# A change to a kernel

A Trainium2 kernel in raw Bass. Each change is traced through the code before it is run; then its result is given, and at the end why.

## The inputs

From the reference program:

~~~python
D_MODEL = 1024
BATCH = 1
SEQ = 512
DEPTH = 1
DEC_BATCH = 8
DEC_SEQ = 1
PAST_LEN = 2048
PAGE_SIZE = 128
ATT_HEADS = 8
ATT_HEAD_DIM = 64
ATT_WIDTH = ATT_HEADS * ATT_HEAD_DIM
MOBA_BLOCK = 256
MOBA_TOPK = 3
ATT_QUERY_CHUNK = 64
M_HEADS = 4
M_WIDTH = D_MODEL
M_V_DIM = M_WIDTH // M_HEADS
M_QK_DIM = M_V_DIM // 2
M_QK_WIDTH = M_HEADS * M_QK_DIM
M_CONV = 4
M_CHUNK = 64
NORM_EPS = 1e-6
NEG_SCORE = -1e30
COLUMN_WIDTHS = (ATT_WIDTH, ATT_WIDTH, ATT_WIDTH, ATT_WIDTH, 2 * M_QK_WIDTH, M_WIDTH, M_WIDTH, M_WIDTH,
                 2 * M_HEADS, D_MODEL, D_MODEL)
kernel_name = "moba_mlstm_gated_parallel_decoder_step"
F32 = jnp.float32
_drawn_inputs = setup_inputs
def setup_inputs(seed: int = 0) -> dict:
    key = jax.random.key(seed)
    ks = jax.random.split(key, 24)
    n_pages = PAST_LEN // PAGE_SIZE
    n_phys = (DEC_BATCH * n_pages * 5) // 4
    d_in = sum(COLUMN_WIDTHS)
    def nrm(k, shape, s=1.0):
        return s * jax.random.normal(k, shape, F32)
    page_table = jax.random.permutation(ks[0], n_phys)[:DEC_BATCH * n_pages]
    page_table = page_table.reshape(DEC_BATCH, n_pages).astype(jnp.int32)
    b_if = jnp.concatenate([nrm(ks[1], (DEPTH, M_HEADS), 0.1),
                            jnp.linspace(3.0, 6.0, M_HEADS, dtype=F32)[None] + nrm(ks[2], (DEPTH, M_HEADS), 0.1)],
                           axis=-1)
    return {
        "x_prompt": nrm(ks[3], (BATCH, SEQ, D_MODEL)),
        "x_sample": nrm(ks[4], (DEC_BATCH, DEC_SEQ, D_MODEL)),
        "cache_k": nrm(ks[5], (DEPTH, n_phys, PAGE_SIZE, ATT_HEADS, ATT_HEAD_DIM)),
        "cache_v": nrm(ks[6], (DEPTH, n_phys, PAGE_SIZE, ATT_HEADS, ATT_HEAD_DIM)),
        "state_C": nrm(ks[7], (DEPTH, DEC_BATCH, M_HEADS, M_V_DIM, M_QK_DIM)),
        "state_n": nrm(ks[8], (DEPTH, DEC_BATCH, M_HEADS, M_QK_DIM)),
        "state_m": nrm(ks[9], (DEPTH, DEC_BATCH, M_HEADS), 0.5),
        "state_conv": nrm(ks[10], (DEPTH, DEC_BATCH, M_CONV - 1, 2 * M_QK_WIDTH)),
        "page_table": page_table,
        "c_prompt": nrm(ks[11], (BATCH, D_MODEL)),
        "c_sample": nrm(ks[12], (DEC_BATCH, D_MODEL)),
        "w_ada": nrm(ks[13], (DEPTH, D_MODEL, 3 * D_MODEL), 0.5 * D_MODEL ** -0.5),
        "b_ada": nrm(ks[14], (DEPTH, 3 * D_MODEL), 0.02),
        "norm_g": 1.0 + nrm(ks[15], (DEPTH, D_MODEL), 0.05),
        "w_in": nrm(ks[16], (DEPTH, D_MODEL, d_in), D_MODEL ** -0.5),
        "b_if": b_if,
        "w_conv": nrm(ks[17], (DEPTH, M_CONV, 2 * M_QK_WIDTH), M_CONV ** -0.5),
        "b_conv": nrm(ks[18], (DEPTH, 2 * M_QK_WIDTH), 0.02),
        "m_norm_g": 1.0 + nrm(ks[19], (DEPTH, M_WIDTH), 0.05),
        "w_att": nrm(ks[20], (DEPTH, ATT_WIDTH, D_MODEL), ATT_WIDTH ** -0.5),
        "w_mlstm": nrm(ks[21], (DEPTH, M_WIDTH, D_MODEL), M_WIDTH ** -0.5),
        "w_out": nrm(ks[22], (DEPTH, D_MODEL, D_MODEL), D_MODEL ** -0.5),
        "final_g": 1.0 + nrm(ks[23], (D_MODEL,), 0.05),
    }
def setup_inputs(seed=0):
    import zlib
    import numpy as np
    out = dict(_drawn_inputs(seed))
    spreads = {}
    factors = {'cache_k': 8.0, 'cache_v': 8.0, 'm_norm_g': 8.0}
    for name, (base, spread) in spreads.items():
        noise = np.random.default_rng([zlib.crc32(name.encode()), seed]).standard_normal(out[name].shape)
        drawn = base * np.exp(spread * noise) if base else spread * noise
        out[name] = __import__('jax').numpy.asarray(drawn.astype(out[name].dtype))
    for name, factor in factors.items():
        out[name] = (out[name] * factor).astype(out[name].dtype)
    return out
~~~

## The kernel

This version passes the check below. Parts that the changes do not touch are left out, as marked.

~~~python
from contextlib import ExitStack
import concourse.bass as bass
from concourse import mybir
ALU = mybir.AluOpType
ACT = mybir.ActivationFunctionType
F32 = mybir.dt.float32
F32R = mybir.dt.float32r
I32 = mybir.dt.int32
AX = mybir.AxisListType.X
P = 128
D = 1024
KT = D // P
T = 512
TT = T // P
B = 8
NT = T + B
HALF = NT // 2
AH, DH = 8, 64
AW = AH * DH
# ... lines 20 to 55 left out
def decoder_step(nc, I, O):
# ... lines 57 to 69 left out
    with ExitStack() as ctx:
# ... lines 71 to 73 left out
        def sem(name):
            assert name not in names
            names.add(name)
            return ctx.enter_context(nc.semaphore(name))
        ps = ctx.enter_context(nc.psum_tensor("ps", [P, 8, 512], F32))
# ... lines 79 to 82 left out
        ident = sb("ident", [P, P])
        ones = sb("ones", [P, P])
# ... lines 85 to 88 left out
        earlier = sb("earlier", [B, NBLK, NBLK])
        headsel = sb("headsel", [P, 2, P])
        groupsum = sb("groupsum", [P, 9])
        own_head = sb("own_head", [P, AH])
# ... lines 93 to 97 left out
        hH = sb("hH", [P, KT, NT], F32R)
        hL = sb("hL", [P, KT, NT], F32R)
# ... lines 100 to 216 left out
        selfp = sb("selfp", [P, B, AH])
        yaS = sb("yaS", [P, PAIRS, B])
        tS = sb("tS", [P, PAIRS, B])
        bsum = sb("bsum", [B, AH, NBLK])
        cmpA = scr[0:B, 0:512].rearrange("p (h n m) -> p h n m", h=AH, n=NBLK)
        cmpB = scr[0:B, 512:1024].rearrange("p (h n m) -> p h n m", h=AH, n=NBLK)
        pen = sb("pen", [B, AH * NBLK])
        pend = scr[0:B, 1024:1536].rearrange("p (b n) -> p b n", b=B)
        mxA = sb("mxA", [P, B * AH])
        mx64 = sb("mx64", [B * AH, 1])
        dg64 = sb("dg64", [B * AH, B * AH])
# ... lines 228 to 277 left out
        sel_pe, sel_dve, sel_act, mx_read = sem("sel_pe"), sem("sel_dve"), sem("sel_act"), sem("mx_read")
        vsum_rdy, ys_mm, ys_ev, selm_rdy, mb_mm, w_exp, w_rdy, wsc_rdy = (
            sem(n) for n in ("vsum_rdy", "ys_mm", "ys_ev", "selm_rdy", "mb_mm", "w_exp", "w_rdy", "wsc_rdy"))
        cv_rdy, sg_rdy, st_mm, vt_mm, vt_ev, mpt_rdy, kt_mm, kw_rdy = (
            sem(n) for n in ("cv_rdy", "sg_rdy", "st_mm", "vt_mm", "vt_ev", "mpt_rdy", "kt_mm", "kw_rdy"))
# ... lines 283 to 300 left out
        def _(sp):
# ... lines 302 to 307 left out
            def value_pages(s, h, first):
                if first and s < KV_SLOTS:
# ... lines 310 to 313 left out
            def step(pages, s, first):
                for i in range(STEP_PAGES):
                    number = sp.value_load(ptab[0:1, bass.ds(first + i, 1)], min_val=0, max_val=n_phys - 1)
# ... lines 317 to 432 left out
        def _(pe):
            mm = nc.tensor.matmul
            tr = nc.tensor.transpose
            def ztile(j, n, xH, xL, ks=KT, part_ready=None, pages_of=None, parts=(0, 1), beside=None):
                s = j % 2
                for half in parts:
                    if half == 0:
                        pe.wait_ge(z_free, n + 1)
                    pe.wait_ge(lo_done, 2 * n + 9 + half)
                    for k in range(half * ks // 2, (half + 1) * ks // 2):
                        if part_ready:
                            pe.wait_ge(part_ready, 2 + k + (half if part_ready is h_lo else 1))
                        for w, xs_ in ((wH, (xH, xL)), (wL, (xH,))):
                            for x in xs_:
                                for a in range(2):
                                    last = mm(ps[:, 2 * s + a, 0:HALF], w[:, s, k, :], x[:, k, a * HALF:(a + 1) * HALF],
                                              start=(k == 0 and w is wH and x is xH), stop=(k == ks - 1 and w is wL))
                        if beside:
                            beside((k,))
                    if half == 0:
                        last.then_inc(z_half, 1)
                if pages_of is not None:
                    last = page_sums(pages_of, 2 * s + 1, HALF)
                if 1 in parts:
                    last.then_inc(z_done, 1)
            def page_sums(h, bank, col):
                pe.wait_ge(vsum_rdy, 2 * h)
                for e in range(2):
                    for c in range(PAIRS):
                        at = col + PAIRS * e + c
                        last = mm(ps[:, bank, at:at + 1], vacc[e][:, c * P:(c + 1) * P], ones[:, 0:1], start=True, stop=True)
# ... lines 464 to 468 left out
            for k in range(KT):
                last = tr(ps[:, 4, 9 * k:9 * k + 9], cN[:, k * P:(k + 1) * P], ident[0:9, 0:9])
            last.then_inc(t_x, 1)
            pe.wait_ge(c_T, 1)
            def modulation(i, bank):
                pe.wait_ge(ld_ada[i % 2], 16 * (i // 2 + 1))
                for k in range(KT):
                    g = k % 4
                    last = mm(ps[32 * g:32 * g + 32, bank, :], (hS if i == W_Q else cT)[:, k, :], ada[:, i % 2, k, :],
                              start=(k < 4), stop=(k >= 4))
                last.then_inc(ada_used, 1)
            def mod_turn(count, slot, bank, col):
                pe.wait_ge(ada_ev, count)
                for j in range(4):
                    last = mm(ps[:, bank, col + 9 * j:col + 9 * j + 9], modp[:, slot, j * P:(j + 1) * P], groupsum[:, :],
                              start=True, stop=True)
                last.then_inc(t_mod, 1)
            def prompt_turn(ks):
                for k in ks:
# ... lines 488 to 491 left out
                    for j in range(TT):
                        last = tr(ps[:, 4 + k % 4, j * P:(j + 1) * P], xt[:, j, k * P:(k + 1) * P], ident[:, :])
# ... lines 494 to 500 left out
            tr(ps[:, 3, P:P + V_ROWS], vrow, ident[0:V_ROWS, 0:V_ROWS]).then_inc(t_x, 1)
            pe.wait_ge(xT_act, 1)
            for k in range(KT):
                last = tr(ps[:, 4, B * k:B * k + B], xsN[:, k * P:(k + 1) * P], ident[0:B, 0:B])
# ... lines 505 to 511 left out
            ztile(0, T_ATT, hH, hL, part_ready=h_lo, parts=(0,))
# ... lines 513 to 517 left out
            for k in range(KT):
                last = tr(ps[:, 6, 24 * k:24 * k + 24], stC[:, k * P:(k + 1) * P], ident[0:24, 0:24])
            last.then_inc(t_x, 1)
            mod_turn(4, 1, 7, 36)
            ztile(1, T_ATT + 1, hH, hL, parts=(0,))
# ... lines 523 to 525 left out
            def gate_logits(ks):
                for k in ks:
                    for x in (hH, hL):
                        for bank, cols in ((4, slice(0, T // 2)), (5, slice(T // 2, NT))):
                            last = mm(ps[0:4 * MH, bank, 0:cols.stop - cols.start], wif2[:, k, :], x[:, k, cols],
# ... lines 531 to 535 left out
            def qk(e, t):
# ... lines 537 to 539 left out
                for q, b, c in (((2, 5, 0), (0, 5, 384), (1, 6, 0), (3, 4, 0)),
# ... lines 541 to 545 left out
                    last = mm(ps[:, b, c:c + (q + 1) * P], qT[r, q * P:(q + 1) * P], kT[r, 0:(q + 1) * P],
                              start=True, stop=True)
                last.then_inc(qk_done, 1)
            def ptrans(e):
                for k, b, c in ((0, 4, 0), (1, 5, 0), (3, 5, 384), (2, 6, 0)):
                    for q in range(k, TT):
                        last = tr(ps[:, b, c + (q - k) * P:c + (q - k + 1) * P], prA[:, e, q, k * P:(k + 1) * P],
                                  ident[:, :])
                last.then_inc(pt_mm, 1)
            def pv(e):
                for k in range(TT):
                    last = mm(ps[DH * e:DH * e + DH, 7, k * P:T], vN[:, k, DH * e:DH * e + DH], pT[:, k, k * P:T],
                              start=(k == 0), stop=(k == TT - 1))
                return last
            def query_copy(e, t, bank):
                pe.wait_ge(selc_rdy, 2 * t + e + 1)
                mm(ps[:, bank, :], selc[:, e, :], qsr[:, 0:AW], start=True, stop=False)
                mm(ps[:, bank, :], selc[:, e, :], qsr[:, AW:2 * AW], start=False, stop=True).then_inc(qbc_mm, 1)
            def attention(t, before):
                n = T_ATT + 4 * t
                if before:
                    ztile(0, n, hH, hL)
                else:
                    ztile(0, n, hH, hL, part_ready=h_lo, parts=(1,), beside=gate_logits)
                if before:
                    pe.wait_ge(pnorm, 2 * t)
                    ptrans(1)
                    ztile(1, n + 1, hH, hL)
                else:
                    pe.wait_ge(qp_ev, 1)
                    pe.wait_ge(st_ev, 1)
                    mm(ps[0:B, 6, :], groupsum[:, 0:B], modp[:, 0, :], start=True, stop=True).then_inc(q_mm, 1)
                    pe.wait_ge(consts, 3)
                    pe.wait_ge(gt_ev, 1)
                    for j in range(TT + 1):
                        tok = slice(j * P, min((j + 1) * P, NT))
                        last = mm(ps[0:tok.stop - tok.start, 5, 8 * j:8 * j + 8], gT[:, tok], pairsum[:, :],
                                  start=True, stop=True)
                    last.then_inc(g_mm, 1)
                    ztile(1, n + 1, hH, hL, parts=(1,))
                    pe.wait_ge(q_lo, 1)
                pe.wait_ge(pt_ev, 2 * t + 1)
                query_copy(0, t, 4)
                if before:
                    pv(1).then_inc(pv_done, 1)
                else:
                    pe.wait_ge(g_dve, 3)
                    for j in range(TT):
                        last = mm(ps[:, 7, MH * j:MH * j + MH], upper[:, :], lf[:, j, :], start=True, stop=(j == 0))
                        for i in range(j):
                            last = mm(ps[:, 7, MH * j:MH * j + MH], ones[:, :], lf[:, i, :], start=False,
                                      stop=(i == j - 1))
                    last.then_inc(g_pe, 1)
                pe.wait_ge(z_free, n + 4)
                qk(0, t)
                ztile(2, n + 2, hH, hL, parts=(0, 1) if before else (0,))
                if not before:
                    pe.wait_ge(g_dve, 4)
                    for j in range(TT):
                        last = tr(ps[0:MH, 7, j * P:(j + 1) * P], ec[:, j, :], ident[:, :])
                    last.then_inc(g_pe, 1)
                    ztile(2, n + 2, hH, hL, parts=(1,))
                    pe.wait_ge(g_dve, 5)
                    for j in range(TT):
                        last = tr(ps[:, 7, MH * j:MH * j + MH], MR[:, j * P:(j + 1) * P], ident[0:MH, 0:MH])
                    last.then_inc(g_pe, 1)
                    ztile(3, n + 3, hH, hL, parts=(0,))
                    pe.wait_ge(g_dve, 6)
                pe.wait_ge(ya_done, t + 1)
                for j in range(TT):
                    last = tr(ps[:, 7, j * P:(j + 1) * P], kT[:, j * P:(j + 1) * P], ident[:, :])
                last.then_inc(kn_mm, 1)
                ztile(3, n + 3, hH, hL, parts=(0, 1) if before else (1,))
                pe.wait_ge(kn_ev, t + 1)
                pe.wait_ge(z_free, n + 5)
                for j in range(TT):
                    last = tr(ps[:, 7, j * P:(j + 1) * P], vT[:, j * P:(j + 1) * P], ident[:, :])
                last.then_inc(vn_mm, 1)
                pe.wait_ge(pnorm, 2 * t + 1)
                ptrans(0)
                pe.wait_ge(vn_ev, t + 1)
                query_copy(1, t, 7)
                qk(1, t)
                pe.wait_ge(qbc_rdy, 2 * t + 2)
                pv(0)
            attention(0, False)
            with pe.Fori(0, PAIRS - 1) as t:
                attention(t + 1, True)
            def spread_max(h):
                pe.wait_ge(selm_rdy, h + 1)
                pe.wait_ge(c_ev, h + 1)
                mm(ps[:, 7, :], selm, MR[:, :], start=True, stop=True).then_inc(mb_mm, 1)
            def mlstm(h, first):
                n = T_ML + 8 * h
                if not first:
                    ztile(0, n, hH, hL)
                    ztile(1, n + 1, hH, hL)
                    spread_max(h)
                    ztile(2, n + 2, hH, hL)
                    ztile(3, n + 3, hH, hL)
                    pe.wait_ge(hn_ev, 2 * h + 1)
                pe.wait_ge(sg_rdy, 2 * h + 2)
                pe.wait_ge(ym_done, h + 1)
                for k, b, c in ((0, 4, 0), (1, 5, 0), (3, 5, 384), (2, 6, 0)):
                    if first and b == 6:
                        pe.wait_ge(mod_rdy, 5)
                    last = mm(ps[:, b, c:c + T - k * P], qkc[:, 1, k * P:(k + 1) * P], qkc[:, 0, k * P:T],
# ... lines 653 to 668 stand in the diff
                        last = tr(ps[:, 7, j * P:(j + 1) * P], mvT[:, u, j * P:(j + 1) * P], ident[:, :])
# ... lines 670 to 687 stand in the diff
                    for k in range(q + 1):
                        last = mm(ps[:, 4 + q, 0:MV + 1], wt[:, k, (q - k) * P:(q - k + 1) * P], v1[:, k, :],
                                  start=(k == 0), stop=(k == q))
                last.then_inc(pv_mm, 1)
                if not first:
                    ztile(2, n + 6, hH, hL)
                ztile(3, n + 7, hH, hL, pages_of=None if first else h)
                pe.wait_ge(hn_ev, 2 * h + 3)
                for u in range(3):
                    for j in range(TT):
                        if u < 2:
                            last = mm(ps[:, 7, u * P:(u + 1) * P], v1[:, j, u * P:(u + 1) * P], kw[:, j, :],
                                      start=(j == 0), stop=(j == TT - 1))
                        else:
                            last = mm(ps[0:1, 7, 2 * P:3 * P], ones[:, 0:1], kw[:, j, :],
                                      start=(j == 0), stop=(j == TT - 1))
                last.then_inc(cc_mm, 1)
                for u in range(2):
                    for j in range(TT):
                        last = tr(ps[:, 4 + u, j * P:(j + 1) * P], hn[:, j, u * P:(u + 1) * P], ident[:, :])
                last.then_inc(ht_mm, 1)
            ztile(0, T_ML, hH, hL)
            pe.wait_ge(pnorm, 2 * PAIRS)
            ptrans(1)
            ztile(1, T_ML + 1, hH, hL)
            pe.wait_ge(pt_ev, 2 * PAIRS + 1)
            pv(1).then_inc(pv_done, 1)
            ztile(2, T_ML + 2, hH, hL)
            ztile(3, T_ML + 3, hH, hL)
            pe.wait_ge(sel_dve, 1)
            for e in range(2):
                last = mm(ps[:, 4, 32 * e:32 * e + 32], headsel[:, e, :], tS[:, :, :].rearrange("p a b -> p (a b)"),
                          start=True, stop=True)
            last.then_inc(sel_pe, 1)
            for a in range(2):
                for t in range(PAIRS):
                    last = tr(ps[0:B, 5 + a, t * P:(t + 1) * P], qkvS[:, 1 + a, t, :], ident[:, :])
            last.then_inc(sel_pe, 1)
            ztile(4, T_ML + 4, hH, hL)
            pe.wait_ge(ya_done, 1 + PAIRS)
            pe.wait_ge(sel_dve, 2)
            for b in range(B):
                last = mm(ps[0:B, 7, 0:P], colsel[:, b, :], score[:, b * P:(b + 1) * P], start=(b == 0), stop=(b == B - 1))
            last.then_inc(sel_pe, 1)
            pe.wait_ge(sel_act, 1)
            modulation(5, 6)
            ztile(5, T_ML + 5, hH, hL)
            pe.wait_ge(ada_ev, 5)
            modulation(6, 6)
            pe.wait_ge(sel_dve, 3)
            mm(ps[:, 7, :], ones[0:B, :], pend.rearrange("p b n -> p (b n)"), start=True, stop=True).then_inc(sel_pe, 1)
            pe.wait_ge(ada_ev, 6)
            mod_turn(5, 1, 6, 0)
            mod_turn(6, 0, 6, 36)
            mlstm(0, True)
            with pe.Fori(0, MH - 1) as h:
                mlstm(h + 1, False)
            ztile(0, T_GATE, hH, hL)
            ztile(1, T_GATE + 1, hH, hL)
            pe.wait_ge(c_ev, 1 + MH)
            pe.wait_ge(ym_done, 1 + MH)
            pe.wait_ge(sam_dve, 1)
            mm(ps[:, 7, 0:64], ones[0:B, :], dgS[:, :, :].rearrange("p b n -> p (b n)"), start=True, stop=True)\
                .then_inc(sam_pe, 1)
            for k in range(KT):
                last = tr(ps[0:11, 4 + k // 4, (k % 4) * P:(k % 4 + 1) * P], preS[:, k, :], ident[:, :])
            last.then_inc(sam_pe, 1)
            ztile(2, T_GATE + 2, hH, hL)
            pe.wait_ge(sam_act, 2)
            for k in range(KT):
                last = tr(ps[0:B, 4 + k // 4, (k % 4) * P:(k % 4 + 1) * P], cvS[:, (k + 4) % KT, :], ident[:, :])
            last.then_inc(sam_pe, 1)
            def last_values(s):
                pe.wait_ge(ld_page[s % 4], 64 * (8 + 2 * (MH - 1) + s // 4 + 1))
                at = (8 * (MH - 1) + s) * 32
                for g in range(STEP_PAGES):
                    last = mm(ps[32 * g:32 * g + 32, 6, :], score[:, at:at + 32], page[:, s % 4, g * AW:(g + 1) * AW],
                              start=(s == 4), stop=(s == 7))
                return last
            for s in (4, 5):
                last_values(s)
            ztile(3, T_GATE + 3, hH, hL, parts=(0,))
# ... lines 770 to 772 left out
            ztile(3, T_GATE + 3, hH, hL, parts=(1,))
# ... lines 774 to 777 left out
            def key_query(e, t):
# ... lines 779 to 782 left out
                for a in range(2):
                    for part in range(2):
                        first = (2 * part + a) * AW
                        last = mm(ps[:, 4 + 2 * e + a, :], selg[:, e, :], kqr[:, first:first + AW],
                                  start=(part == 0), stop=(part == 1))
                last.then_inc(kq_mm, 1)
            with pe.Fori(0, 3) as t:
                n = T_GATE + 4 * t + 4
                for e in range(2):
                    key_query(e, t)
                    ztile(0, n + 2 * e, hH, hL)
                    ztile(1, n + 2 * e + 1, hH, hL)
            pe.wait_ge(sam_dve, 3)
            pe.wait_ge(kq_used, 2 + 6)
            mm(ps[:, 7, 64:96], ones[0:B, :], dgS[:, :, 0:MH], start=True, stop=True).then_inc(sam_pe, 1)
            pe.wait_ge(ya_lo, 1)
            for j in range(8):
# ... lines 800 to 803 left out
                ztile(j, T_WA + j, yaH, yaL, PAIRS)
                if j == 5:
                    pe.wait_ge(fin_dve, 1)
                    mm(ps[:, 4, 0:64], ones[:, :], sqS[:, :, :].rearrange("p k b -> p (k b)"), start=True, stop=True)\
# ... lines 808 to 811 left out
            for j in range(4):
                mm(ps[:, 6, j * P:(j + 1) * P], modT[:, 20 + j, B:B + 1].broadcast_to([P, P]), ident[:, :],
                   start=True, stop=True)
            for j in range(4):
                last = tr(ps[0:B, 7, j * P:(j + 1) * P], modT[:, 20 + j, 0:B], ident[:, :])
            last.then_inc(fin_pe, 1)
            with pe.Fori(0, 2) as t:
                for j in range(4):
                    ztile(j, T_WM + 4 * t + j, hH, hL)
            def out_turn(s, j):
                pe.wait_ge(ot_rdy, j + 1)
                pe.wait_ge(y_acc, j + 1)
                for i in range(TT):
                    tr(ps[:, 4 + 2 * s, i * P:(i + 1) * P], oT[:, s, i * P:(i + 1) * P], ident[:, :])
                tr(ps[0:B, 5 + 2 * s, 0:P], oT[:, s, T:NT], ident[:, :]).then_inc(ot_mm, 1)
            ztile(0, T_OUT, uH, uL, part_ready=u_lo)
            ztile(1, T_OUT + 1, uH, uL)
            out_turn(0, 0)
            ztile(2, T_OUT + 2, uH, uL)
            out_turn(1, 1)
            ztile(3, T_OUT + 3, uH, uL)
            out_turn(0, 2)
            def out_tokens(i):
                pe.wait_ge(z_free, T_OUT + (5 if i < 2 else 6))
                for k in range(KT):
                    for u, w in ((uH, hH), (uH, hL), (uL, hH)):
                        last = mm(ps[:, i, :], u[:, k, i * P:(i + 1) * P], w[:, k, 0:D // 2],
# ... lines 839 to 844 left out
            for k in range(KT):
                g = k % 4
                last = mm(ps[32 * g:32 * g + 32, 4, :], uS[:, k, :], wraw[:, :, k, :], start=(k < 4), stop=(k >= 4))
# ... lines 848 to 850 left out
            mm(ps[0:B, 5, :], groupsum[:, 0:B], groups, start=True, stop=True).then_inc(ot_mm, 1)
# ... lines 852 to 854 left out
        def _(act):
# ... lines 856 to 1048 left out
            act.wait_ge(sel_pe, 2)
# ... lines 1050 to 1071 left out
            def choice_weights():
                act.wait_ge(sel_dve, 6)
# ... lines 1074 to 1078 left out
            def decays(h, first):
# ... lines 1080 to 1087 left out
                if first:
                    choice_weights()
            def mlstm(h, first):
                n, quad = T_ML + 8 * h, T_ML // 4 + 2 * h
                if first:
# ... lines 1093 to 1110 left out
                for u in range(2):
                    act.wait_ge(vt_mm, 2 * h + u + 1)
                    f(v1[:, :, u * P:(u + 1) * P], ps[:, 7, :].rearrange("p (j n) -> p j n", j=TT), ACT.Copy)\
                        .then_inc(vt_ev, 1)
                    if first:
# ... lines 1116 to 1131 left out
                if not first:
# ... lines 1133 to 1135 left out
                if first:
# ... lines 1137 to 1290 left out
        def _(pool):
# ... lines 1292 to 1307 left out
            fill(ident[:, :], 0.0, [[-1, P]], 1, ALU.not_equal, 1.0).then_inc(consts, 1)
# ... lines 1309 to 1315 left out
            nc.gpsimd.memset(ones[:, :], 1.0)
# ... lines 1317 to 1326 left out
            for g in range(4):
                chain(nc.gpsimd.affine_select(out=own_head[:, :], in_=own_head[:, :], compare_op=ALU.not_equal, fill=1.0,
                                              base=-40 * g, pattern=[[-1, AH]], channel_multiplier=1))
# ... lines 1330 to 1346 left out
            def attention(t, first, last):
                n = T_ATT + 4 * t
                if first:
# ... lines 1350 to 1458 left out
        def _(dve):
# ... lines 1460 to 1474 left out
            v.tensor_scalar(rstd[:, :], ss[:, :], 1.0 / D, EPS, ALU.mult, ALU.add).then_inc(x_var, 1)
# ... lines 1476 to 1491 left out
            def bias_added(part, bank, col):
                n = part.stop - part.start
                return tt(modT[:, part, :], ps[:, bank, col:col + 9 * n].rearrange("p (k n) -> p k n", n=9),
                          over(vcol[:, V_BA + part.start:V_BA + part.stop], 9), ALU.add)
            def prompt_part(k):
                dve.wait_ge(xT_act, k // 2 + 1)
                v.tensor_scalar(xT[:, k, :], xT[:, k, :], hscale[:, k, B:B + 1], modT[:, k, B:B + 1], ALU.mult, ALU.add)\
# ... lines 1499 to 1502 left out
            def prompt_half(half, bank):
# ... lines 1504 to 1507 left out
                v.scalar_tensor_tensor(hscale[:, part, :], modT[:, 8 + 4 * half:12 + 4 * half, :], 1.0,
                                       over(vcol[:, V_G + 4 * half:V_G + 4 * half + 4], 9), ALU.add, ALU.mult).then_inc(mod_rdy, 2)
# ... lines 1510 to 1512 left out
                tt(hS[:, part, 0:B], hS[:, part, 0:B], modT[:, part, 0:B], ALU.add).then_inc(h_dve, 1)
# ... lines 1514 to 1523 left out
            def gates_in():
                dve.wait_ge(g_mm, 1)
                dve.wait_ge(ld_small, 64)
                tt(G[:, 0:TT, :], ps[:, 5, 0:32].rearrange("p (j n) -> p j n", n=8),
                   bif[:, :].unsqueeze(1).broadcast_to([P, TT, 8]), ALU.add)
                tt(G[0:B, TT, :], ps[0:B, 5, 32:40], bif[0:B, :], ALU.add).then_inc(g_dve, 1)
# ... lines 1530 to 1544 left out
            def gate_stabilisers():
                dve.wait_ge(g_pe, 3)
                tt(mt[:, :, :].rearrange("p j h -> p (j h)"), ps[:, 7, 0:16], bc[:, :, :].rearrange("p j h -> p (j h)"),
                   ALU.add).then_inc(g_dve, 1)
                chain(tt(gs[:, 0, :], lf[0:B, TT, :], m0[:, :], ALU.add))
# ... lines 1550 to 1552 left out
            def states_convolved():
# ... lines 1554 to 1556 left out
                chain(tt(cvP[:, :, :], cvP[:, :, :], over(vcol[:, V_BC:V_BC + KT], B), ALU.add))
                for j in (1, 2):
                    chain(tt(cvS[:, :, :], st3[:, :, :, j], over(vcol[:, V_WC + j * KT:V_WC + (j + 1) * KT], B), ALU.mult))
                    chain(tt(cvP[:, :, :], cvP[:, :, :], cvS[:, :, :], ALU.add))
            def causal_max(e, t):
                dve.wait_ge(qk_done, 2 * t + e + 1)
                for q, b, c in ((3, 4, 0), (2, 5, 0), (0, 5, 384), (1, 6, 0)):
                    own = ps[:, b, c + q * P:c + (q + 1) * P]
                    last = tt(own, own, cmask[:, :], ALU.add)
                chain(last)
                for q, b, c in ((3, 4, 0), (2, 5, 0), (0, 5, 384), (1, 6, 0)):
                    last = v.tensor_reduce(mx[:, q:q + 1], ps[:, b, c:c + (q + 1) * P], AX, ALU.max)
# ... lines 1569 to 1581 left out
            def key_sums(s, t):
                v.tensor_reduce(score[:, bass.ds((8 * t + s) * 32, 32)],
                                page[:, s % 4, :].rearrange("p (g n) -> p g n", n=DH), AX, ALU.add)\
# ... lines 1585 to 1599 left out
                if before:
                    key_step(7, t - 1)
                else:
                    gate_max()
                inverse_sums(0, t)
                if before:
                    key_step(6, t - 1)
                    key_step(5, t - 1)
                else:
                    gate_stabilisers()
                    states_convolved()
                key_products(0 if before else 1, t)
                causal_max(1, t)
                key_sums(0 if before else 1, t)
                inverse_sums(1, t)
                key_step(3, t)
                for s in (1, 2, 4) if before else (2, 4):
                    key_step(s, t)
                output_gated(t)
            dve.wait_ge(consts, 3)
            for e in range(2):
                v.tensor_copy(selc[:, e, :], rowsel[:, e, :]).then_inc(selc_rdy, 1)
            attention(0, False)
            with dve.Fori(0, PAIRS - 1) as t:
                chain.loop(t, 2 * 1 + 2 * 1 + 5 * 1)
                attention(t + 1, True)
            chain.end(PAIRS - 1)
            def convolve(e, h):
                dve.wait_ge(z_free, T_ML + 8 * h + 3 + e)
                dve.wait_ge(ym_done, h + 1)
                acc = ps[:, 4 + e, :]
                def tap(j):
                    return vcol[:, bass.ds(h + (V_WC + KT * j + MH * e), 1)]
                chain(v.tensor_scalar(acc, pre[:, e, 0:T], tap(0), vcol[:, bass.ds(h + (V_BC + MH * e), 1)],
                                      ALU.mult, ALU.add))
                for j in range(1, 4):
                    last = v.scalar_tensor_tensor(acc, pre[:, e, j:j + T], tap(j), acc, ALU.mult, ALU.add)
                    if j < 3:
                        chain(last)
                last.then_inc(cv_rdy, 1)
            dve.wait_ge(ya_done, 1 + PAIRS)
            dve.wait_ge(z_free, T_ATT + 4 * PAIRS + 1)
            tt(tS[:, :, :], qkvS[:, 0], qkvS[:, 1], ALU.mult).then_inc(sel_dve, 1)
            for s in (7, 6, 5):
                key_step(s, LAST)
            for slot in range(KV_SLOTS):
                dve.wait_ge(page_free[slot], 1 + 2 * PAIRS)
            dve.wait_ge(sel_dve, 1)
            dve.sem_inc(sel_dve, 1)
            dve.wait_ge(st_k, 16 * (1 + PAIRS))
            dve.wait_ge(st_v, 16 * (1 + PAIRS))
            dve.wait_ge(v_one, 2)
            dve.wait_ge(sel_pe, 1)
            chain(v.tensor_copy(selfp[:, :, :].rearrange("p b (t e) -> p e t b", e=2),
                                ps[:, 4, 0:64].rearrange("p (e t b) -> p e t b", e=2, t=PAIRS)))
            dve.wait_ge(sel_act, 1)
            convolve(0, 0)
            convolve(1, 0)
            dve.wait_ge(sel_pe, 3)
            chain(v.tensor_reduce(bsum[:, :, :], ps[0:B, 7, 0:P].rearrange("p (n w h) -> p h n w", n=NBLK, w=2),
                                  AX, ALU.add))
            sm = bsum[:, :, :].unsqueeze(2).broadcast_to([B, AH, NBLK, NBLK])
            sn = bsum[:, :, :].unsqueeze(3).broadcast_to([B, AH, NBLK, NBLK])
            tt(cmpA, sm, sn, ALU.is_gt)
            chain(tt(cmpB, sm, sn, ALU.is_equal))
            chain(tt(cmpB, cmpB, earlier[:, :, :].unsqueeze(1).broadcast_to([B, AH, NBLK, NBLK]), ALU.mult))
            chain(tt(cmpA, cmpA, cmpB, ALU.add))
            chain(v.tensor_reduce(pen[:, :].rearrange("p (h n) -> p h n", n=NBLK), cmpA, AX, ALU.add))
            chain(v.tensor_scalar(pen[:, :], pen[:, :], float(TOPK), NEG, ALU.is_ge, ALU.mult))
            tt(pend, pen[:, :].unsqueeze(1).broadcast_to([B, B, AH * NBLK]), over(ident[0:B, 0:B], AH * NBLK),
               ALU.mult).then_inc(sel_dve, 1)
            dve.wait_ge(sel_pe, 4)
            sc = score.rearrange("p (b n w h) -> p b n w h", b=B, n=NBLK, w=2)
            for w in range(2):
                last = tt(sc[:, :, :, w, :], sc[:, :, :, w, :],
                          ps[:, 7, :].rearrange("p (b h n) -> p b n h", b=B, h=AH), ALU.add)
            chain(last)
            dve.wait_ge(t_mod, 6)
            bias_added(slice(16, 24), 6, 0).then_inc(mod_rdy, 1)
            by_bh = score.rearrange("p (b g h) -> p b h g", b=B, g=PAGES)
# ... lines 1680 to 1689 stand in the diff
            def choice_sums():
                dve.wait_ge(sel_act, 2)
# ... lines 1692 to 1698 stand in the diff
                tt(selfp[:, :, :], selfp[:, :, :], mx3, ALU.mult).then_inc(sel_dve, 1)
                dve.wait_ge(sel_dve, 8)
            def value_pair(s, h, first):
                e, half = s // 4, s % 4 // 2
                dve.wait_ge(pool_mult, 3 * PAIRS - 1 + 8 * h + s + 2)
                if half == 0:
                    v.tensor_reduce(vhalf, vpairs[0], AX, ALU.add).then_inc(pair_free[0], 1)
                    return
                if not first:
                    dve.wait_ge(z_done, T_ML + 8 * h + 10)
                dve.wait_ge(pair_free[0], 2 * h + e + 1)
                v.tensor_reduce(vacc[e], vpairs[1], AX, ALU.add).then_inc(pair_free[1], 1)
                dve.wait_ge(pair_free[1], 2 * h + e + 1)
                dve.sem_inc(vsum_rdy, 1)
            def norm(h):
                low, inv, var = (ps[:, 6, MV + 8 + 4 * i:MV + 12 + 4 * i] for i in range(3))
                den = ps[:, 4:8, MV]
                dve.wait_ge(hn_ev, 2 * h + 2)
                chain(v.tensor_scalar(dl[:, 1, :], den, -1.0, None, ALU.mult))
                chain(tt(low, dl[:, 1, :], den, ALU.max))
                chain(tt(low, low, em[:, :, bass.ds(h, 1)].rearrange("p j o -> p (j o)"), ALU.max))
                chain(v.reciprocal(inv, low))
                chain(v.tensor_copy(dl[:, 4, :], inv))
                chain(tt(var, inv, dl[:, 4, :], ALU.mult))
                chain(tt(var, var, ssm[:, :], ALU.mult))
                v.tensor_scalar(dl[:, 3, :], var, 1.0 / MV, EPS, ALU.mult, ALU.add).then_inc(rs1_rdy, 1)
                dve.wait_ge(rs2_rdy, h + 1)
                chain(v.reciprocal(var, dl[:, 1, :]))
                tt(dl[:, 2, :], var, dl[:, 4, :], ALU.mult).then_inc(norm_rdy, 1)
            def samples_joined():
                dve.wait_ge(g_act, 3)
                awf = aw[:, :, :].rearrange("p a h -> p (a h)")
                tt(dgS[:, :, :], awf.unsqueeze(1).broadcast_to([B, B, 2 * MH]), over(ident[0:B, 0:B], 2 * MH), ALU.mult)\
                    .then_inc(sam_dve, 1)
                tt(cvS[:, :, :], cvS[:, :, :], cvP[:, :, :], ALU.add).then_inc(sam_dve, 1)
            def mlstm(h, first):
                n = T_ML + 8 * h
                if not first:
                    convolve(0, h)
                    convolve(1, h)
                if first:
                    choice_sums()
                else:
                    value_pair(4, h - 1, h == 1)
                dve.wait_ge(st_mm, h + 1)
                dve.wait_ge(w_rdy, h + 1)
                for k, b, c in ((0, 4, 0), (1, 5, 0), (3, 5, 384), (2, 6, 0)):
                    last = v.scalar_tensor_tensor(wt[:, k, 0:T - k * P], wt[:, k, 0:T - k * P], KSCALE,
                                                  ps[:, b, c:c + T - k * P], ALU.mult, ALU.mult)
                last.then_inc(mpt_rdy, 1)
                if first:
                    choice_total()
                else:
                    value_pair(6, h - 1, h == 1)
                dve.wait_ge(kt_mm, h + 1)
                dve.wait_ge(wsc_rdy, h + 1)
                v.scalar_tensor_tensor(kw, ps[:, 6, :].rearrange("p (j n) -> p j n", j=TT), KSCALE, over(wsc[:, :], P),
                                       ALU.mult, ALU.mult)\
                    .then_inc(kw_rdy, 1)
                if first:
                    choice_normalise()
                norm(h)
                value_pair(0, h, first)
                if h == MH - 1:
                    samples_joined()
                dve.wait_ge(z_free, n + 10)
                dve.wait_ge(ht_mm, h + 1)
                for u in range(2):
                    last = v.scalar_tensor_tensor(ps[:, 4 + u, :], ps[:, 4 + u, :], vcol[:, bass.ds(2 * h + (V_MG + u), 1)],
                                                  go[:, u, 0:T], ALU.mult, ALU.mult)
                chain(last)
                tt(ymT[:, bass.ds(2 * h, 2), 0:T], ps[:, 4:6, :], gz[:, :, 0:T], ALU.mult).then_inc(ym_done, 1)
                value_pair(2, h, first)
            for h in range(MH):
                mlstm(h, h == 0)
            dve.wait_ge(ym_done, 1 + MH)
            dve.wait_ge(sam_pe, 1)
            v.tensor_copy(abc[:, :, :].rearrange("p b n -> p (b n)"), ps[:, 7, 0:64]).then_inc(abc_rdy, 1)
            dve.wait_ge(abc_rdy, 1)
            v4 = vS[:, :, :].rearrange("p (h u) b -> p h u b", u=2)
# ... lines 1779 to 1788 left out
            chain(tt(nN, nN, nT, ALU.add))
            chain(tt(nT, nN, qS, ALU.mult))
            chain(v.tensor_reduce(dS[:, 0, :], nT, AX, ALU.add))
# ... lines 1792 to 1795 left out
            tt(dgS[:, :, 0:MH], dS[:, 2, :].unsqueeze(1).broadcast_to([B, B, MH]), over(ident[0:B, 0:B], MH), ALU.mult)\
                .then_inc(sam_dve, 1)
            dve.wait_ge(sam_pe, 4)
            tt(vacc[1].rearrange("p (h n) -> p h n", h=AH), ps[:, 6, :].rearrange("p (h n) -> p h n", h=AH),
# ... lines 1800 to 1806 left out
            inv_t = mxA[:, :].rearrange("p (b t e) -> p e t b", b=B, e=2)
# ... lines 1808 to 1812 left out
            chain(tt(tS[:, :, :], tS[:, :, :], yaS[:, :, :], ALU.add))
            chain(tt(yaT[:, :, T:NT], yaT[:, :, T:NT], tS[:, :, :], ALU.mult))
            dve.sem_inc(ya_rdy, 1)
            def new_state(e, t, leaving=None):
# ... lines 1817 to 1825 left out
                tt(cW[e], cW[e], cS[:, e], ALU.add).then_inc(cnew_rdy, 1)
# ... lines 1827 to 1832 left out
                v.tensor_reduce(Cq[:, :, bass.ds(2 * t + e, 1)].rearrange("p k o -> p (k o)"),
                                cS[:, e].rearrange("p (k n) -> p k n", k=KT), AX, ALU.add).then_inc(c_used, 1)
# ... lines 1835 to 1859 left out
            chain(v.tensor_reduce(rmsS[:, :, :], ps[:, 4, 0:64].rearrange("p (h u b) -> p h b u", u=2, b=B), AX, ALU.add))
            v.tensor_scalar(rmsS[:, :, :], rmsS[:, :, :], 1.0 / MV, EPS, ALU.mult, ALU.add).then_inc(fin_dve, 1)
# ... lines 1862 to 1873 left out
            with dve.Fori(0, 2) as t:
                for j in range(4):
# ... lines 1876 to 1879 left out
                    tt(sgm[:, bass.ds(c, 1), :], sgm[:, bass.ds(c, 1), :], sga[:, bass.ds(c, 1), :], ALU.add)\
# ... lines 1881 to 1884 left out
            def turned(j, count):
                col = slice(j * P, (j + 1) * P)
                dve.wait_ge(ot_mm, count)
                tt(xN[:, :, col], xN[:, :, col], ps[:, 4 + 2 * (j % 2), :].rearrange("p (i n) -> p i n", i=TT), ALU.add)
                tt(xs2[:, col], xs2[:, col], ps[0:B, 5 + 2 * (j % 2), 0:P], ALU.add).then_inc(y_acc, 1)
# ... lines 1890 to 1894 left out
            def added(x, acc, alpha, count):
                dve.wait_ge(ot_mm, count)
                chain(tt(acc, acc, alpha, ALU.mult))
                tt(x[:, second], x[:, second], acc, ALU.add).then_inc(y_acc, 1)
# ... lines 1899 to 1929 left out
            chain(v.tensor_reduce(rstd[:, :], ssq[:, 0:4].rearrange("p c j -> p j c"), AX, ALU.add))
            v.tensor_scalar(ss[:, :], rstd[:, :], 1.0 / D, EPS, ALU.mult, ALU.add).then_inc(y_var, 1)
# ... lines 1932 to 1944 left out
_OUTS = [("y_p", (1, T, D)), ("y_s", (B, 1, D)),
         ("k_p", (1, 1, T, AH, DH)), ("v_p", (1, 1, T, AH, DH)),
         ("C_p", (1, 1, MH, MV, MQ)), ("n_p", (1, 1, MH, MQ)), ("m_p", (1, 1, MH)),
         ("conv_p", (1, 1, 3, D)),
         ("k_s", (1, B, 1, AH, DH)), ("v_s", (1, B, 1, AH, DH)),
# ... lines 1950 to 1966 left out
~~~

## The check

Each version is built for the chip and then run in the instruction-level simulator with its race detector on. The run must end, and the outputs must be finite and agree with the reference within bounds. A version can fail by a data race, a semaphore race, a deadlock, NaN or inf, wrong values, a read of memory that it has not written, or a refusal by the build. The simulator fills memory that was never written with NaN and refuses most reads of bytes that still belong to an earlier tile.

## Change 1, to the kernel above

~~~diff
--- before.py
+++ after.py
@@ -653,16 +653,19 @@
                               start=True, stop=True)
                 last.then_inc(st_mm, 1)
                 if first:
+                    spread_max(0)
                     pe.wait_ge(sel_dve, 4)
-                    tr(ps[0:B * AH, 7, 0:P], mxA[:, :], ident[:, :]).then_inc(sel_pe, 1)
+                    tr(ps[0:B * AH, 6, 256:256 + P], mxA[:, :], ident[:, :]).then_inc(sel_pe, 1)
+                    ztile(2, n + 6, hH, hL, parts=(0,))
                     pe.wait_ge(sel_dve, 5)
-                    mm(ps[:, 7, 128:192], ones[0:B * AH, :], dg64[:, :], start=True, stop=True).then_inc(sel_pe, 1)
-                    pe.wait_ge(mx_read, 1)
-                    spread_max(0)
-                    ztile(2, n + 6, hH, hL)
+                    mm(ps[:, 6, 384:448], ones[0:B * AH, :], dg64[:, :], start=True, stop=True).then_inc(sel_pe, 1)
+                    ztile(2, n + 6, hH, hL, parts=(1,))
                 pe.wait_ge(w_exp, h + 1)
                 pe.wait_ge(z_free, n + 6)
                 for u in range(2):
+                    if first and u == 1:
+                        pe.wait_ge(sel_dve, 7)
+                        mm(ps[:, 6, 448:512], ones[:, :], mxA[:, :], start=True, stop=True).then_inc(sel_pe, 1)
                     if u == 1:
                         pe.wait_ge(vt_ev, 2 * h + 1)
                     for j in range(TT):
@@ -670,18 +673,14 @@
                     last.then_inc(vt_mm, 1)
                     if not first:
                         ztile(u, n + 4 + u, hH, hL)
+                pe.wait_ge(mpt_rdy, h + 1)
                 if first:
-                    pe.wait_ge(vt_ev, 2)
-                    pe.wait_ge(sel_dve, 7)
-                    mm(ps[:, 7, 256:320], ones[:, :], mxA[:, :], start=True, stop=True).then_inc(sel_pe, 1)
-                pe.wait_ge(mpt_rdy, h + 1)
+                    pe.wait_ge(mx_read, 2)
                 for j in range(TT):
                     last = tr(ps[:, 6, j * P:(j + 1) * P], qkc[:, 1, j * P:(j + 1) * P], ident[:, :])
                 last.then_inc(kt_mm, 1)
                 pe.wait_ge(vt_ev, 2 * h + 2)
                 pe.wait_ge(v_one, 1)
-                if first:
-                    pe.wait_ge(mx_read, 2)
                 for q in (0, 1, 3, 2):
                     if q == 2:
                         pe.wait_ge(kw_rdy, h + 1)
@@ -1680,10 +1679,10 @@
             mx3 = mxA[:, :].rearrange("p (b h) -> p b h", b=B)
             v.tensor_reduce(mx3, by_bh, AX, ALU.max).then_inc(sel_dve, 1)
             dve.wait_ge(sel_pe, 5)
-            chain(v.tensor_reduce(mx64[:, :], ps[0:B * AH, 7, 0:P], AX, ALU.max))
+            chain(v.tensor_reduce(mx64[:, :], ps[0:B * AH, 6, 256:256 + P], AX, ALU.max))
             v.tensor_scalar(dg64[:, :], ident[0:B * AH, 0:B * AH], mx64[:, 0:1], None, ALU.mult).then_inc(sel_dve, 1)
             dve.wait_ge(sel_pe, 6)
-            chain(tt(mx3, ps[:, 7, 128:192].rearrange("p (b h) -> p b h", b=B), selfp[:, :, :], ALU.max))
+            chain(tt(mx3, ps[:, 6, 384:448].rearrange("p (b h) -> p b h", b=B), selfp[:, :, :], ALU.max))
             dve.sem_inc(mx_read, 1)
             tt(by_bh, by_bh, over(mx3, PAGES), ALU.subtract)
             tt(selfp[:, :, :], selfp[:, :, :], mx3, ALU.subtract).then_inc(sel_dve, 1)
@@ -1692,7 +1691,7 @@
                 v.tensor_reduce(mx3, by_bh, AX, ALU.add).then_inc(sel_dve, 1)
             def choice_total():
                 dve.wait_ge(sel_pe, 7)
-                chain(tt(mx3, ps[:, 7, 256:320].rearrange("p (b h) -> p b h", b=B), selfp[:, :, :], ALU.add))
+                chain(tt(mx3, ps[:, 6, 448:512].rearrange("p (b h) -> p b h", b=B), selfp[:, :, :], ALU.add))
                 dve.sem_inc(mx_read, 1)
             def choice_normalise():
                 chain(v.reciprocal(mx3, mx3))
~~~

### Trace

1. Hunks.
- Hunk 1 (PE, first head): `spread_max(0)` moves ahead of the selection work. The `mxA` transpose goes to `ps[0:64, 6, 256:384]`, the `dg64` matmul to `ps[:, 6, 384:448]`. `ztile(2, n + 6)` is split into halves. `pe.wait_ge(mx_read, 1)` is removed. The sum matmul moves into the `u == 1` trip and writes `ps[:, 6, 448:512]`.
- Hunk 2 (PE): `pe.wait_ge(vt_ev, 2)` and the old sum matmul are removed. `mx_read >= 2` moves ahead of the bank 6 key transposes.
- Hunk 3 (DVE): two reads move from bank 7 to bank 6.
- Hunk 4 (DVE): `choice_total` reads `ps[:, 6, 448:512]`.

2. Columns of bank 6. T = 512, P = 128. The score matmul for `(2, 6, 0)` writes `ps[:, 6, 0:T - 2*P]`, columns 0:256. The new ranges 256:384, 384:448 and 448:512 are disjoint from it and from each other, and 512 is the bank's end. Shapes: `mxA` is [128, 64], transposed to [64, 128]. Both matmuls give [128, 64]. The operands are unchanged SBUF tensors, and the outputs are PSUM.

3. Written-bits. The new writes in bank 6 clear bits there. The Trainium skill, page "PSUM — Partial Sum Buffer", states that a first matmul clears the bits of the bank and leaves the data. The score matmul has `start=True, stop=True`, so no group is open, and columns 0:256 keep their values.

4. Earlier users of bank 6. `mod_turn(5, 1, 6, 0)` and `mod_turn(6, 0, 6, 36)` are read by `bias_added(slice(16, 24), 6, 0).then_inc(mod_rdy, 1)`. PE has `pe.wait_ge(mod_rdy, 5)` before the bank 6 score matmul, and all new writes follow it. The `modulation` results are covered by `ada_ev >= 6`, which PE waits for before `mlstm(0, True)`.

5. `spread_max(0)` writes all of bank 7, now before `sel_dve >= 4`. Does it overrun a DVE reader? The previous content is the `pend` matmul (`sel_pe` = 4). DVE reads it after `dve.wait_ge(sel_pe, 4)`:
`tt(sc[...], sc[...], ps[:, 7, :].rearrange(...), ALU.add)`, then `chain(last)`.
Before the change, `sel_dve >= 4` and `mx_read >= 1` stood ahead of `spread_max(0)`. Now its own waits are `selm_rdy >= 1` and `c_ev >= 1`, whose producers are left out. One printed wait remains, `pe.wait_ge(mod_rdy, 5)`. DVE's order is: bank 7 reads, `chain(last)`, `dve.wait_ge(t_mod, 6)`, `bias_added(...).then_inc(mod_rdy, 1)`. Count of `mod_rdy`: `prompt_half` adds 2 per half, for two halves, giving 4. The `bias_added` increment makes 5, which agrees with the constant. The initial value and the body of `chain` are left out. As printed, increment 5 follows the chained bank 7 reads and PE waits for it ahead of `spread_max(0)`, which closes this.

6. Deadlock from the earlier `spread_max(0)`? It needs `selm_rdy >= 1` before PE gives `sel_pe` 5 and 6. In ACT, `choice_weights()` (`sel_dve >= 6`) is called near the end of `decays`. The `selm_rdy` increment is in left-out lines, so no cycle can be shown.

7. Transpose and `dg64` matmul against DVE in bank 6.
- Transpose: after `sel_dve >= 4`, increments `sel_pe` to 5. DVE reads 256:384 after `sel_pe >= 5`, chains, and increments `sel_dve` to 5.
- Matmul into 384:448: after `sel_dve >= 5`, so after that read. It gives `sel_pe` 6, and DVE reads after `sel_pe >= 6`, then `mx_read` becomes 1.
- `ztile(2, ...)` has `s = 0` and writes banks 0 and 1 only. `z_half` is incremented in part 0 and `z_done` in part 1, once each, as before.
Each pair is ordered by a printed wait.

8. Sum matmul into `ps[:, 6, 448:512]`. Its waits, in PE order: `w_exp >= 1`, `z_free >= n + 6`, then the `u = 0` transposes into bank 7, then `sel_dve >= 7`. `sel_dve` values: 1 `tS`, 2 `sem_inc`, 3 `pend`, 4 max, 5 `dg64`, 6 `selfp` subtract, 7 the reduce in `choice_sums`. So `mxA` holds the sums when read, and the read of 384:448 (before 6) is done.

9. What does DVE do after increment 7? In `mlstm(0, True)`:
`choice_sums()`, `dve.wait_ge(st_mm, 1)`, `dve.wait_ge(w_rdy, 1)`, then
`scalar_tensor_tensor(wt[:, k, ...], wt[:, k, ...], KSCALE, ps[:, b, c:c + T - k * P], ...)` for (0,4,0), (1,5,0), (3,5,384), (2,6,0), and `last.then_inc(mpt_rdy, 1)`.
The fourth reads `ps[:, 6, 0:256]` on all 128 partitions. `st_mm` is already 1. PE's sum matmul writes bank 6 on all 128 partitions. Is either ordered behind the other?
- PE behind DVE: `pe.wait_ge(mpt_rdy, h + 1)` stands after the `u` loop, so after the matmul. Increment 7 of `sel_dve` comes before the DVE read and says nothing about it.
- DVE behind PE: `dve.wait_ge(sel_pe, 7)` is in `choice_total`, called after the four reads.
- Through `w_rdy`: its producer is left out. It is the same wait as in the old code, where the sum matmul came after `vt_ev >= 2`. The new matmul precedes the `u = 1` transposes, so an order would exist only if `w_rdy` followed `sel_pe` 7 or `vt_mm` 2. The printed ACT lines put `decays` ahead of the `vt_mm` loop and show no such link.
PE's matmul is released by increment 7, DVE's reads wait only for `st_mm` and `w_rdy`, and nothing printed orders the two accesses. The columns differ, 448:512 against 0:256. The same PSUM page states that a TensorE write and a VectorE read in one bank and quadrant collide even at disjoint columns. This is an unordered pair in bank 6.

10. Removed `vt_ev >= 2`. It guarded the old bank 7 write against ACT's copy. That write is gone, and `pe.wait_ge(vt_ev, 2 * h + 2)` still precedes the `v1` matmuls.

11. Moved `mx_read >= 2`. `choice_total` reads 448:512 after `sel_pe >= 7`, then increments `mx_read` to 2. The key transposes over all of bank 6 wait for `mpt_rdy >= 1` and `mx_read >= 2`. DVE reaches both before `dve.wait_ge(kt_mm, 1)`, so there is no cycle. The `wt` matmuls into bank 7 (q = 3) come later on PE and remain covered.

12. Heads 1 to 3 have `first` false. Their PE sequence is unchanged, and the semaphore totals match the old code.

13. Weighing. Shapes, values and counts hold. Step 5 closes on `mod_rdy >= 5`, and step 6 shows no cycle. Step 9 leaves the sum matmul into bank 6 unordered against DVE's read of `ps[:, 6, 0:256]`. The bytes are disjoint, so the failure depends on the detector working by bank, and a link through the unseen `w_rdy` could close it. The forecast is a PSUM bank conflict in the first head.

Verdict before the run: it fails with a data race (chance of passing: 27 in 100).

### Result

The version failed with a data race.

~~~text
PsumBankConflict: PSUM bank conflict (core 0): PE WRITE(ps) and the earlier DVE READ(ps) both use PSUM bank 6, partitions 0-31, and nothing orders them: the earlier instruction is DVE instruction #228 and engine PE is only synchronized with DVE instructions through #224.
Prior Instruction I-8979 : DVE TensorScalarPtr out=[dt.float32@sb_arenaB_set+8524:[[11904, 128], [1, 256]]] in=[dt.float32@sb_arenaB_set+8524:[[11904, 128], [1, 256]], 0.08838834764831845, dt.float32@ps_set+3072:[[4096, 128], [1, 256]]] op0=AluOpType.mult reverse0=False op1=AluOpType.mult reverse1=False apply_transpose=False is_tensor_scalar_addr=False is_scalar_tensor_tensor=True is_tensor_tensor_scan=False negate_second_output=False  update:S[mpt_rdy]++1
Current Instruction I-4391 :  PE Matmult wait:S[sel_dve]>=7 out=[dt.float32@ps_set+3520:[[4096, 128], [1, 64]]] in=[dt.float32@sb_mxA_set:[[64, 128], [1, 64]], dt.float32@sb_ones_set:[[128, 128], [1, 128]]] start_tensor_calc=True stop_tensor_calc=True tile_size=(128, 128) tile_position=(0, 0)  update:S[sel_pe]++1
~~~

## Trying a fix

Step 9 found it: PE I-4391, the sum matmul into `ps[:, 6, 448:512]` waiting on `sel_dve` 7, is unordered with DVE I-8979 (#228), which reads `ps[:, 6, 0:256]` and raises `mpt_rdy`; PE knows DVE through #224. The matmul must follow `mpt_rdy`.

~~~diff
--- before.py
+++ after.py
@@ -664,7 +664,4 @@
                 pe.wait_ge(z_free, n + 6)
                 for u in range(2):
-                    if first and u == 1:
-                        pe.wait_ge(sel_dve, 7)
-                        mm(ps[:, 6, 448:512], ones[:, :], mxA[:, :], start=True, stop=True).then_inc(sel_pe, 1)
                     if u == 1:
                         pe.wait_ge(vt_ev, 2 * h + 1)
@@ -676,4 +673,6 @@
                 pe.wait_ge(mpt_rdy, h + 1)
                 if first:
+                    pe.wait_ge(sel_dve, 7)
+                    mm(ps[:, 6, 448:512], ones[:, :], mxA[:, :], start=True, stop=True).then_inc(sel_pe, 1)
                     pe.wait_ge(mx_read, 2)
                 for j in range(TT):
~~~

After `mpt_rdy` 1 all four DVE score reads are done, so the matmul has bank 6 free. DVE waits for `sel_pe` 7 only after raising `mpt_rdy`, so no cycle arises; `mx_read` 2 then guards the key transposes. Counts stay the same. The wait after the `u` loop is the one that later heads use. The remaining risk is a later fault which the stop concealed, such as one resting on left-out ACT lines. Chance of passing: 88 in 100.

The patched version passed the check.

The run confirms the order through `mpt_rdy` and shows no further fault in the simulator; the patched version was not run on a chip. The patch cures the fault. It gives up issuing the sum matmul ahead of the `u == 1` transposes: the matmul now follows the score reads too, with `choice_total`'s read and the key transposes behind it as before. The other bank 6 placements and the early `spread_max(0)` stay.

## Why change 1 failed

Two engines that access one PSUM bank and quadrant need an order even where their columns are disjoint; the message and the Trainium skill, page "PSUM — Partial Sum Buffer", agree on this. In the original kernel the sum matmul wrote bank 7, which the four score reads do not touch.

On a chip (not run), an overlap in time would raise a collision error and can corrupt the read, according to that page.

The trace in hindsight. The forecast before the first run was right, and step 9 decided it. The result settles both doubts of step 13: the detector reports disjoint columns of one bank, and `w_rdy` gives no order between the pair. Steps 4, 5 and 6 rested on left-out lines: the `ada_ev` producer, the `mod_rdy` count with the body of `chain`, and the `selm_rdy` increment. Step 9's remark on `w_rdy` did too. The patched version keeps the early `spread_max(0)` and passes, so in the simulator steps 5 and 6 hold.

To carry over. When a matmul output moves into free columns of a PSUM bank, list every access of another engine, read or write, to that bank in the quadrants that the matmul writes, whatever its columns. Check that waits, direct or through other engines, put the matmul after each such access or the access after the matmul.
